# A change to a kernel

A Trainium2 kernel in Tile. Each change is traced through the code before it is run; then its result is given, and at the end why.

## The inputs

From the reference program:

~~~python
D_MODEL = 1024
BATCH = 1
SEQ = 512
DEPTH = 1
HEAD_DIM = 64
A_HEADS = 8
B_HEADS = 8
IDX_HEADS = 8
IDX_DIM = 64
DILATED_PATTERNS = ((128, 1), (512, 4), (2048, 16))
TOPK_MAX = 256
D_A = A_HEADS * HEAD_DIM
D_B = B_HEADS * HEAD_DIM
D_FF = ((8 * D_MODEL + 767) // 768) * 256
ROPE_THETA = 10000.0
RMS_EPS = 1e-6
BLOCK = 128
ATTN_SCALE = HEAD_DIM ** -0.5
IDX_SCALE = (IDX_DIM ** -0.5) * (IDX_HEADS ** -0.5)
IN_SPLITS = (D_A, D_A, D_A, D_B, HEAD_DIM, HEAD_DIM, IDX_HEADS * IDX_DIM, IDX_DIM, IDX_HEADS, D_MODEL, D_MODEL)
IN_OFFSETS = tuple(int(o) for o in np.cumsum(IN_SPLITS)[:-1])
D_IN = int(sum(IN_SPLITS))
kernel_name = 'hybrid_dilated_dsa_gated_block'
_drawn_inputs = setup_inputs
def setup_inputs(seed: int = 0) -> dict:
    key = jax.random.key(seed)
    ks = jax.random.split(key, 12)
    f32 = jnp.float32
    def dense(k, shape, fan_in):
        return jax.random.normal(k, shape, f32) * fan_in ** -0.5
    def gain(k, shape):
        return 1.0 + 0.02 * jax.random.normal(k, shape, f32)
    return {
        'x': jax.random.normal(ks[0], (BATCH, SEQ, D_MODEL), f32),
        'norm_mix': gain(ks[1], (DEPTH, D_MODEL)),
        'w_in': dense(ks[2], (DEPTH, D_MODEL, D_IN), D_MODEL),
        'w_up_a': dense(ks[3], (DEPTH, D_A, D_MODEL), D_A),
        'w_up_b': dense(ks[4], (DEPTH, D_B, D_MODEL), D_B),
        'w_out': dense(ks[5], (DEPTH, D_MODEL, D_MODEL), D_MODEL),
        'norm_ffn': gain(ks[6], (DEPTH, D_MODEL)),
        'w_gate': dense(ks[7], (DEPTH, D_MODEL, D_FF), D_MODEL),
        'w_up': dense(ks[8], (DEPTH, D_MODEL, D_FF), D_MODEL),
        'w_down': dense(ks[9], (DEPTH, D_FF, D_MODEL), D_FF),
        'norm_final': gain(ks[10], (D_MODEL,)),
    }
def setup_inputs(seed=0):
    import zlib
    import numpy as np
    out = dict(_drawn_inputs(seed))
    spreads = {}
    factors = {'norm_mix': 4.492, 'norm_ffn': 3.75, 'norm_final': 2.921}
    for name, (base, spread) in spreads.items():
        noise = np.random.default_rng([zlib.crc32(name.encode()), seed]).standard_normal(out[name].shape)
        drawn = base * np.exp(spread * noise) if base else spread * noise
        out[name] = __import__('jax').numpy.asarray(drawn.astype(out[name].dtype))
    for name, factor in factors.items():
        out[name] = (out[name] * factor).astype(out[name].dtype)
    return out
~~~

## The kernel

This version passes the check below.

~~~python
import math
from contextlib import ExitStack, contextmanager
import numpy as np
import concourse.bass as bass
import concourse.tile as tile
from concourse import mybir
from concourse._compat import with_exitstack
from concourse.masks import make_identity
F32 = mybir.dt.float32
F32R = mybir.dt.float32r
AF = mybir.ActivationFunctionType
ALU = mybir.AluOpType
P = 128
T = 512
D = 1024
KT = D // P
NB = T // P
HD = 64
NH = 8
DFF = 2816
NF = DFF // P
D_IN = 4808
TOPK = 128
EPS = 1e-6
NEG = -1.0e30
LOWEST = -3.0e38
ATTN_SCALE = HD ** -0.5
IDX_SCALE = (64 ** -0.5) * (8 ** -0.5)
QA, KA, VA, QB, KB, VB, QI, KI, WI, GA, GB = (
    0, 512, 1024, 1536, 2048, 2112, 2176, 2688, 2752, 2760, 3784)
@with_exitstack
def hybrid_block(ctx: ExitStack, tc: tile.TileContext, x, norm_mix, w_in, w_up_a, w_up_b, w_out,
                 norm_ffn, w_gate, w_up, w_down, norm_final, c_rope, c_mask, out):
    nc = tc.nc
    x2 = x.rearrange("b t d -> (b t) d")
    out2 = out.rearrange("b t d -> (b t) d")
    win, wua, wub, wo = w_in[0], w_up_a[0], w_up_b[0], w_out[0]
    wg, wu, wd = w_gate[0], w_up[0], w_down[0]
    const = ctx.enter_context(tc.tile_pool(name="const", bufs=1))
    kp = ctx.enter_context(tc.tile_pool(name="kp", bufs=1))
    small = ctx.enter_context(tc.tile_pool(name="small", bufs=4))
    at_stack = ExitStack()
    wp = at_stack.enter_context(tc.tile_pool(name="wp", bufs=1))
    ap = at_stack.enter_context(tc.tile_pool(name="ap", bufs=1))
    levels = {}
    @contextmanager
    def level(n):
        saved = tc.cur_priority
        tc.cur_priority = levels.get(n, 1000000 * n)
        try:
            yield
        finally:
            levels[n] = tc.cur_priority
            tc.cur_priority = saved
    def k2(dt=F32, name="k2"):
        return kp.tile([P, 512], dt, tag="k2", bufs=K2, name=name)
    K2 = 41
    RAW, WB = 5, 8
    RAW2, WB2 = 5, 8
    NFP = 12
    TKL = 4
    VAB = 3
    LOWB = 1
    PRE = 1
    PLO = [(0, 1)]
    PLOA = (1, 0, 1, 1)
    YB = 4
    DOTF = 1.5
    ident = const.tile([P, P], F32, name="ident")
    make_identity(nc, ident)
    warm = const.tile([P, 1], F32, name="warm")
    nc.scalar.activation(warm, ident[:, 0:1], AF.Sqrt)
    xs = []
    tc.cur_priority = 1000000
    def load_x(b):
        halves = []
        for h in range(2):
            t = k2(name=f"x_{b}_{h}")
            nc.sync.dma_start(t, x2[b * P:(b + 1) * P, h * 512:(h + 1) * 512])
            halves.append(t)
        return halves
    WMAX = 512
    cnt = [0]
    def chunk(src, cols, kts=KT, per=2, pool_lo=None):
        res = []
        n = sum(c for _, c in cols)
        sv = src.rearrange("(k p) c -> p k c", p=P)
        for k0 in range(0, kts, per):
            a = min(per, kts - k0)
            raw = wp.tile([P, WMAX], F32, tag="raw", bufs=RAW, name="raw")[:, :a * n].rearrange("p (a c) -> p a c", a=a)
            o = 0
            for c0, cn in cols:
                nc.sync.dma_start(raw[:, :, o:o + cn], sv[:, k0:k0 + a, c0:c0 + cn])
                o += cn
            hi = wp.tile([P, WMAX], F32R, tag="whi", bufs=WB, name="whi")[:, :a * n].rearrange("p (a c) -> p a c", a=a)
            lo = wp.tile([P, WMAX], F32R, tag="wlo", bufs=WB, name="wlo")[:, :a * n].rearrange("p (a c) -> p a c", a=a)
            nc.scalar.activation(hi, raw, AF.Copy)
            cnt[0] += 1
            who = pool_lo or PLO[0]
            eng = nc.gpsimd if who[cnt[0] % len(who)] else nc.vector
            eng.tensor_tensor(lo, raw, hi.bitcast(F32), op=ALU.subtract)
            for j in range(a):
                res.append((hi[:, j], lo[:, j]))
        return res
    def mm3(o, l, r, start, stop):
        nc.tensor.matmul(o, l[0], r[0], start=start, stop=False)
        nc.tensor.matmul(o, l[0], r[1], start=False, stop=False)
        nc.tensor.matmul(o, l[1], r[0], start=False, stop=stop)
    ps_stack = ExitStack()
    ps = ps_stack.enter_context(tc.tile_pool(name="ps", bufs=1, space=bass.MemoryType.PSUM))
    def acc(name="acc"):
        return ps.tile([P, 512], F32, tag="acc", bufs=3, name=name)
    def trp(name="tr"):
        return ps.tile([P, 512], F32, tag="tr", bufs=2, name=name)
    def sps(name="s"):
        return ps.tile([P, 512], F32, tag="s", bufs=3, name=name)
    gs = const.tile([16, P], F32, name="gs")
    nc.sync.dma_start(gs[0:8, :], norm_mix.rearrange("o (k p) -> (o k) p", p=P))
    nc.sync.dma_start(gs[8:16, :], norm_ffn.rearrange("o (k p) -> (o k) p", p=P))
    xs.append(load_x(0))
    W_I1 = chunk(win, [(QI, 256)], pool_lo=(0,))
    for b in range(1, NB):
        xs.append(load_x(b))
    rope = const.tile([P, NB, 2, HD], F32, name="rope")
    nc.sync.dma_start(rope, c_rope)
    gp = trp("gp")
    nc.tensor.transpose(gp[:, :16], gs, ident[:16, :16])
    gT = const.tile([P, 16], F32, name="gT")
    nc.vector.tensor_copy(gT, gp[:, :16])
    def rstd_of(ss, n, name, r=None):
        v = small.tile([P, n], F32, tag="rstd_v", name=f"{name}_v")
        nc.vector.tensor_scalar(v, ss, 1.0 / D, EPS, op0=ALU.mult, op1=ALU.add)
        s = small.tile([P, n], F32, tag="rstd_s", name=f"{name}_s")
        nc.scalar.activation(s, v, AF.Sqrt)
        r = const.tile([P, n], F32, name=f"{name}_r") if r is None else r
        nc.vector.reciprocal(s, s)
        t = small.tile([P, n], F32, tag="rstd_t", name=f"{name}_t")
        for i in range(2):
            if n == 1:
                nc.vector.scalar_tensor_tensor(t, s, v, s, op0=ALU.mult, op1=ALU.mult)
            else:
                nc.vector.tensor_tensor(t, s, s, op=ALU.mult)
                nc.vector.tensor_tensor(t, t, v, op=ALU.mult)
            nc.vector.tensor_scalar(t, t, -0.5, 1.5, op0=ALU.mult, op1=ALU.add)
            nc.vector.tensor_tensor(r if i else s, s, t, op=ALU.mult)
        return r
    def row_bcast(r, name, alloc, pool=None):
        p_ = alloc("rb")
        for b in range(NB):
            nc.tensor.transpose(p_[:, b * P:(b + 1) * P], r[:, b:b + 1].to_broadcast([P, P]), ident)
        t = pool.tile([P, 512], F32, name=name) if pool else k2(name=name)
        nc.vector.tensor_copy(t, p_)
        return t
    hT = [(k2(F32R, f"hTh{k}"), k2(F32R, f"hTl{k}")) for k in range(KT)]
    rs1 = const.tile([P, NB], F32, name="rs1")
    def load_hT(b):
        with level(0):
            turn_x(b)
        ssh = small.tile([P, 2], F32, name="ssh")
        for h in range(2):
            jk = ap.tile([P, 512], F32, tag="sm", bufs=4, name="junk")
            nc.scalar.activation(jk, xs[b][h], AF.Square, accum_out=ssh[:, h:h + 1])
        ss = small.tile([P, 1], F32, name="ss1")
        nc.vector.tensor_tensor(ss, ssh[:, 0:1], ssh[:, 1:2], op=ALU.add)
        rstd_of(ss, 1, f"rs1{b}", rs1[:, b:b + 1])
    def turn_x(b):
        for kk in range(0, KT, 4):
            p_ = (trp if b % 2 else sps)("xT")
            for j in range(4):
                k = kk + j
                nc.tensor.transpose(p_[:, j * P:(j + 1) * P], xs[b][k // 4][:, (k % 4) * P:(k % 4 + 1) * P], ident)
            for j in range(4):
                k = kk + j
                hi, lo = hT[k]
                nc.scalar.activation(hi[:, b * P:(b + 1) * P], p_[:, j * P:(j + 1) * P], AF.Copy, scale=gT[:, k:k + 1])
                nc.vector.scalar_tensor_tensor(lo[:, b * P:(b + 1) * P], p_[:, j * P:(j + 1) * P], gT[:, k:k + 1],
                                               hi[:, b * P:(b + 1) * P].bitcast(F32), op0=ALU.mult, op1=ALU.subtract)
    queue = []
    debt = [0.0]
    def fill(us):
        debt[0] += us
        with level(3):
            while queue and debt[0] > 0:
                cost, part = queue.pop(0)
                part()
                debt[0] -= cost
        if not queue:
            debt[0] = min(debt[0], 0.0)
    def drain(until=0):
        with level(3):
            while len(queue) > until:
                queue.pop(0)[1]()
        debt[0] = 0.0
    def proj_parts(get_w, n, b, done, alloc=None):
        p_ = []
        def part(k0):
            if k0 == 0:
                p_.append(acc("proj"))
            W = get_w()
            for k in range(k0, k0 + 4):
                hi, lo = hT[k]
                mm3(p_[0][:, :n], (hi[:, b * P:(b + 1) * P], lo[:, b * P:(b + 1) * P]), W[k], k == 0, k == KT - 1)
            if k0 + 4 == KT:
                done(p_[0])
        return [(12 * n / 2400, lambda k0=k0: part(k0)) for k0 in (0, 4)]
    def lazily(make):
        got = []
        def get():
            if not got:
                got.append(make())
            return got[0]
        return get
    def rope_to(z, src, nh, b):
        r = rs1[:, b:b + 1]
        s3 = src.rearrange("p (h d) -> p h d", d=HD)
        if nh <= 4:
            t1 = k2(name="t1")
            t1, t2 = t1[:, :nh * HD], t1[:, 256:256 + nh * HD]
        else:
            t1, t2 = k2(name="t1")[:, :nh * HD], k2(name="t2")[:, :nh * HD]
        t13 = t1.rearrange("p (h d) -> p h d", d=HD)
        t23 = t2.rearrange("p (h d) -> p h d", d=HD)
        C = rope[:, b, 0, :].unsqueeze(1).to_broadcast([P, nh, HD])
        Sn = rope[:, b, 1, 0:32].unsqueeze(1).to_broadcast([P, nh, 32])
        Sp = rope[:, b, 1, 32:64].unsqueeze(1).to_broadcast([P, nh, 32])
        nc.vector.scalar_tensor_tensor(t13, s3, r, C, op0=ALU.mult, op1=ALU.mult)
        nc.vector.scalar_tensor_tensor(t23[:, :, 0:32], s3[:, :, 32:64], r, Sn, op0=ALU.mult, op1=ALU.mult)
        nc.vector.scalar_tensor_tensor(t23[:, :, 32:64], s3[:, :, 0:32], r, Sp, op0=ALU.mult, op1=ALU.mult)
        nc.gpsimd.tensor_tensor(z, t1, t2, op=ALU.add)
    HALF = [slice(0, 64), slice(64, 128)]
    def heads_T(zs, slot, name):
        p_ = acc(name)
        for b in range(NB):
            nc.tensor.transpose(p_[:, b * P:(b + 1) * P], zs[b][:, slot * P:(slot + 1) * P], ident)
        return p_
    def queries_T(zs, slot, name):
        p_ = heads_T(zs, slot, name)
        q = [k2(F32R, f"{name}{h}") for h in range(2)]
        for h, (r, o) in enumerate((HALF, HALF[::-1])):
            nc.scalar.activation(q[h][r, :], p_[r, :], AF.Copy)
            nc.vector.tensor_tensor(q[h][o, :], p_[r, :], q[h][r, :].bitcast(F32), op=ALU.subtract)
        return q
    def key_T(zs, slot, name):
        p_ = heads_T(zs, slot, name)
        hi, lo = k2(F32R, name + "h"), k2(F32R, name + "l")
        nc.scalar.activation(hi, p_, AF.Copy)
        nc.vector.tensor_tensor(lo, p_, hi.bitcast(F32), op=ALU.subtract)
        return (hi, hi), lo
    def keys_T(zs, slot, name):
        p_ = heads_T(zs, slot, name)
        hi, lo = [k2(F32R, f"{name}{h}") for h in range(2)], k2(F32R, name + "l")
        for h, r in enumerate(HALF):
            nc.scalar.activation(hi[h][r, :], p_[r, :], AF.Copy)
            nc.scalar.activation(hi[h][HALF[1 - h], :], p_[r, :], AF.Copy)
            nc.vector.tensor_tensor(lo[r, :], p_[r, :], hi[h][r, :].bitcast(F32), op=ALU.subtract)
        return hi, lo
    def mqa_parts(base, get_w1, extra, res, tiles):
        n2 = 328 if extra == "wi" else 384
        zs = lazily(lambda: [k2(name=f"z1_{b}") for b in range(2)] + [k2(name=f"z2_{b}") for b in range(NB)])
        z1 = lambda b: zs()[b // 2][:, (b % 2) * 256:(b % 2 + 1) * 256]
        z2 = lambda b: zs()[2 + b][:, :384]
        get_w2 = lazily(lambda: chunk(win, [(base + 256, n2)], per=1))
        def done1(p_, b):
            rope_to(z1(b), p_[:, :256], 4, b)
        def done2(p_, b):
            rope_to(z2(b)[:, :320], p_[:, :320], 5, b)
            nc.gpsimd.tensor_copy(z2(b)[:, 320:384], z2(b)[:, 256:320])
            if extra == "wi":
                nc.vector.tensor_scalar(tiles[:, b, :], p_[:, 320:328], rs1[:, b:b + 1], IDX_SCALE, op0=ALU.mult, op1=ALU.mult)
            else:
                v = tiles()
                nc.scalar.activation(v[:, b, 0:64], p_[:, 320:384], AF.Copy, scale=rs1[:, b:b + 1])
                nc.vector.scalar_tensor_tensor(v[:, b, 64:128], p_[:, 320:384], rs1[:, b:b + 1],
                                               v[:, b, 0:64].bitcast(F32), op0=ALU.mult, op1=ALU.subtract)
        first = [proj_parts(get_w1, 256, b, lambda p_, b=b: done1(p_, b)) for b in range(NB)]
        second = [proj_parts(get_w2, n2, b, lambda p_, b=b: done2(p_, b)) for b in range(NB)]
        def turn(i, z, slot):
            return [(0.43, lambda: res.__setitem__(i, (queries_T if i else key_T)([z(b) for b in range(NB)], slot, f"mqa{i}")))]
        return (first, second, [turn(1, z1, 0), turn(2, z1, 1)], [turn(0, z2, 2), turn(3, z2, 0), turn(4, z2, 1)])
    va = {}
    def va_parts(c):
        get_w = lazily(lambda: chunk(win, [(VA + 256 * c, 256)]))
        def done(p_, b):
            for pr in (2 * c, 2 * c + 1):
                if b == 0:
                    va[pr] = ap.tile([P, NB, 2, P], F32R, tag="va", bufs=VAB, name=f"va{pr}")
                src = p_[:, pr % 2 * P:(pr % 2 + 1) * P].rearrange("p (s d) -> p s d", s=2)
                vh, vl = va[pr][:, b, :, 0:64], va[pr][:, b, :, 64:128]
                nc.scalar.activation(vh, src, AF.Copy, scale=rs1[:, b:b + 1])
                nc.vector.scalar_tensor_tensor(vl, src, rs1[:, b:b + 1], vh.bitcast(F32), op0=ALU.mult, op1=ALU.subtract)
        return [proj_parts(get_w, 256, b, lambda p_, b=b: done(p_, b)) for b in range(NB)]
    qkA = {}
    def qka_parts(pr):
        get_w = lazily(lambda: chunk(win, [(QA + P * pr, P), (KA + P * pr, P)]))
        zs = lazily(lambda: [k2(name=f"zA{b}") for b in range(2)])
        z = lambda b: zs()[b // 2][:, (b % 2) * 256:(b % 2 + 1) * 256]
        def turn():
            qkA[pr] = [turn([z(b) for b in range(NB)], s, f"qk{s}A{pr}") for s, turn in enumerate((queries_T, keys_T))]
        return ([proj_parts(get_w, 256, b, lambda p_, b=b: rope_to(z(b), p_[:, :256], 4, b)) for b in range(NB)],
                [(0.86, turn)])
    def gate_parts(base, c, store):
        get_w = lazily(lambda: chunk(win, [(base + c * 256, 256)]))
        def part(m, k0, p_):
            if k0 == 0:
                p_.append(acc("gate"))
            W = get_w()
            for k in range(k0, k0 + 2):
                l = (W[k][0][:, m * P:(m + 1) * P], W[k][1][:, m * P:(m + 1) * P])
                mm3(p_[0], l, hT[k], k == 0, k == KT - 1)
            if k0 + 2 == KT:
                t = k2(name="gate")
                nc.vector.tensor_tensor(t, p_[0], rb1[0], op=ALU.mult)
                nc.scalar.activation(t, t, AF.Tanh, scale=0.5)
                store.append(t)
        res = []
        for m in range(2):
            p_ = []
            res.append([(6 * 512 / 2400, lambda m=m, k0=k0, p_=p_: part(m, k0, p_)) for k0 in range(0, KT, 2)])
        return res
    def flat(*lists):
        return [x for l in lists for x in l]
    def qk(o, q, k, half, b, w):
        r = HALF[half]
        qs = slice(b * P, (b + 1) * P)
        return [(o[:, :w], q[half][:, qs], k[0][half][:, :w]), (o[:, :w], q[half][r, qs], k[1][r, :w])]
    def qk_units(units, name):
        tiles = [sps(name) for _ in units]
        mms = [qk(t, q, k, half, b, (b + 1) * P) for t, (q, k, half, b) in zip(tiles, units)]
        for i in range(2):
            for m in mms:
                nc.tensor.matmul(*m[i], start=i == 0, stop=i == 1)
        return tiles
    zero = const.tile([P, P], F32, name="zero")
    nc.gpsimd.memset(zero, 0.0)
    maskb = {0: const.tile([P, P], F32, name="maskb0")}
    nc.gpsimd.affine_select(out=maskb[0], in_=zero, compare_op=ALU.is_ge, fill=NEG, base=0,
                            pattern=[[-1, P]], channel_multiplier=1)
    top, cur = {}, {}
    def topk_rounds(r0, r1):
        for r in range(r0, r1):
            for b in (3, 2, 1):
                w = (b + 1) * P
                src = score[b] if r == 0 else cur[b]
                nc.vector.max(top[b][:, 8 * r:8 * r + 8], src[:, :w])
            if r < TOPK // 8 - 1:
                for b in (3, 2, 1):
                    w = (b + 1) * P
                    src = score[b] if r == 0 else cur[b]
                    nc.vector.match_replace(cur[b][:, :w], top[b][:, 8 * r:8 * r + 8], src[:, :w], LOWEST)
    def topk_mask(b):
        w = (b + 1) * P
        thr = top[b][:, TOPK - 1:TOPK]
        need = small.tile([P, 1], F32, name="need")
        e0 = ap.tile([P, TOPK], F32, tag="e0", bufs=1, name="e0")
        nc.vector.tensor_scalar(e0, top[b], thr, None, op0=ALU.is_equal, op1=ALU.add, accum_out=need)
        eq = ap.tile([P, 512], F32, tag="eq", bufs=1, name="eq")[:, :w]
        nc.vector.tensor_scalar(eq, score[b][:, :w], thr, None, op0=ALU.is_equal)
        cs = cur[b][:, :w]
        nc.vector.tensor_tensor_scan(cs, eq, eq, 0.0, op0=ALU.add, op1=ALU.bypass)
        nc.vector.scalar_tensor_tensor(eq, cs, need, eq, op0=ALU.is_le, op1=ALU.mult)
        nc.vector.scalar_tensor_tensor(eq, score[b][:, :w], thr, eq, op0=ALU.is_gt, op1=ALU.add)
        nc.vector.tensor_scalar(score[b][:, :w], eq, 1.0, -NEG, op0=ALU.subtract, op1=ALU.mult)
        maskb[b] = score[b]
    PTW = 3 * 384 + 512
    def pt_view(t, j0, n, c0, c):
        v = bass.AP(tensor=t.tensor, offset=t.offset + j0 * 384 + c0, ap=[t.ap[0], [384, n], [1, c]])
        return v
    class Head:
        def __init__(self, q, k, half, mask, v, store):
            self.q, self.k, self.half, self.mask, self.v, self.store = q, k, half, mask, v, store
            self.ph = self.pl = None
        def softmax(self, p_, b):
            w = (b + 1) * P
            sm = ap.tile([P, 512], F32, tag="sm", bufs=4, name="sm")[:, :w]
            st = small.tile([P, 3], F32, name="st", bufs=8)
            nc.vector.tensor_tensor_reduce(sm, p_[:, :w], self.mask(b), -ATTN_SCALE, 3.0e38, ALU.add, ALU.min, st[:, 0:1])
            nc.scalar.activation(sm, sm, AF.Exp, bias=st[:, 0:1], scale=-1.0, accum_out=st[:, 1:2])
            nc.vector.reciprocal(st[:, 2:3], st[:, 1:2])
            nc.gpsimd.tensor_scalar(sm, sm, st[:, 2:3], 1.0, op0=ALU.mult, op1=ALU.mult)
            return sm
        def turn(self, sm, b):
            if self.ph is None:
                self.ph = ap.tile([P, PTW], F32R, tag="pth", bufs=2, name="pth")
                self.pl = ap.tile([P, PTW], F32R, tag="ptl", bufs=2, name="ptl")
            t_ = trp("pT")
            for j in range(b + 1):
                nc.tensor.transpose(t_[:, j * P:(j + 1) * P], sm[:, j * P:(j + 1) * P], ident)
            oh = pt_view(self.ph, 0, b + 1, b * P, P)
            ol = pt_view(self.pl, 0, b + 1, b * P, P)
            t3 = t_[:, :(b + 1) * P].rearrange("p (j c) -> p j c", c=P)
            nc.scalar.activation(oh, t3, AF.Copy)
            nc.vector.tensor_tensor(ol, t3, oh.bitcast(F32), op=ALU.subtract)
        def values(self):
            y = sps("y")
            for j in range(NB):
                ph, pl = (t[:, j * 512:j * 384 + 512] for t in (self.ph, self.pl))
                v = self.v(j)
                if j == NB - 1:
                    nc.tensor.matmul(y[0:64, j * P:], v[:, 0:64], pl, start=False, stop=False)
                nc.tensor.matmul(y[:, j * P:], v, ph, start=j == 0, stop=j == NB - 1)
                if j < NB - 1:
                    nc.tensor.matmul(y[0:64, j * P:], v[:, 0:64], pl, start=False, stop=False)
            low = ap.tile([64, 512], F32, tag="low", bufs=LOWB, name="low")
            nc.scalar.activation(low, y[64:128, :], AF.Copy)
            nc.vector.tensor_tensor(self.store(), y[0:64, :], low, op=ALU.add)
    heads = {}
    turning, ready = [], []
    def attn_step(t, make, us):
        units = []
        for half, u in ((0, t), (1, t - 2)):
            if 0 <= u < 32:
                if u % 4 == 0:
                    heads[half] = make(u // 4, half)
                units.append((heads[half], 3 - u % 4))
        with level(2):
            if units:
                tiles = qk_units([(h.q, h.k, h.half, b) for h, b in units], "sc")
            for h in ready:
                h.values()
            ready.clear()
            new = [(h, h.softmax(p_, b), b) for (h, b), p_ in zip(units, tiles)] if units else []
            for h, sm, b in turning:
                h.turn(sm, b)
                if b == 0:
                    ready.append(h)
            turning[:] = new
        fill(us)
    def split(y):
        yh, yl = k2(F32R, "yh"), k2(F32R, "yl")
        nc.scalar.activation(yh, y, AF.Copy)
        nc.vector.tensor_tensor(yl, y, yh.bitcast(F32), op=ALU.subtract)
        return yh, yl
    yA, yB = {}, {}
    mA, mB, mT = [], [], []
    vb = lazily(lambda: ap.tile([P, NB, P], F32R, name="vb"))
    def head_of(pr, half):
        rows = HALF[half]
        def store():
            if half == 0:
                if pr < 4:
                    yA[pr] = kp.tile([P, 512], F32, tag="y", bufs=YB, name=f"A{pr}y")
                else:
                    yB[pr - 4] = ap.tile([P, 512], F32, tag="eq" if pr == 7 else "cur", bufs=1 if pr == 7 else 3, name=f"B{pr}y")
            return (yA[pr] if pr < 4 else yB[pr - 4])[rows, :]
        if pr < 4:
            q, k = qkA[pr]
            return Head(q, k, half, lambda b: lc[:, (3 - b) * P:], lambda j: va[pr][:, j, half], store)
        return Head(bT[pr - 3], bT[0], half, lambda b: maskb[b][:, :(b + 1) * P], lambda j: vb()[:, j], store)
    pe_order = ExitStack()
    pe_order.enter_context(tc.manual_schedule(engines={mybir.EngineType.PE}))
    wis = const.tile([P, NB, 8], F32, name="wis")
    idxT, bT = {}, {}
    first, second, turn1, turn2 = mqa_parts(QI, lambda: W_I1, "wi", idxT, wis)
    V0, (P0, TP0) = va_parts(0), qka_parts(0)
    load_hT(0)
    load_hT(1)
    queue += first[0]
    drain()
    load_hT(2)
    queue += first[1]
    drain()
    load_hT(3)
    queue += flat(first[2], first[3], second[0], turn1[0], second[1], turn1[1], second[2], second[3], V0[0], turn2[0], V0[1], turn2[1], turn2[2])
    drain()
    rb1 = [row_bcast(rs1, "rb1", acc)]
    lc = const.tile([P, 512], F32, name="lc")
    nc.sync.dma_start(lc, c_mask)
    queue += flat(V0[2], V0[3], *P0)
    score = {}
    for b in (3, 2, 1):
        w = (b + 1) * P
        score[b] = sc = ap.tile([P, 512], F32, tag="score", bufs=3, name=f"score{b}")
        for hp in range(4):
            for s, p_ in enumerate(qk_units([(idxT[1 + hp], idxT[0], s, b) for s in range(2)], "dots")):
                h = 2 * hp + s
                rl = ap.tile([P, 512], F32, tag="sm", bufs=4, name="relu")
                nc.scalar.activation(rl[:, :w], p_[:, :w], AF.Relu)
                if h == 0:
                    nc.vector.tensor_scalar(sc[:, :w], rl[:, :w], wis[:, b, h:h + 1], None, op0=ALU.mult)
                else:
                    nc.vector.scalar_tensor_tensor(sc[:, :w], rl[:, :w], wis[:, b, h:h + 1], sc[:, :w], op0=ALU.mult, op1=ALU.add)
            fill(DOTF)
        nc.gpsimd.affine_select(out=sc[:, b * P:w], in_=sc[:, b * P:w], compare_op=ALU.is_ge, fill=LOWEST, base=0,
                                pattern=[[-1, P]], channel_multiplier=1)
    drain()
    for b in (3, 2, 1):
        top[b] = const.tile([P, TOPK], F32, name=f"top{b}")
        cur[b] = ap.tile([P, 512], F32, tag="cur", bufs=3, name=f"cur{b}")
    with level(TKL):
        topk_rounds(0, TOPK // 8)
        for b in (3, 2, 1):
            topk_mask(b)
    PLO[0] = PLOA
    parts = []
    (P1, T1), (P2, T2), (P3, T3) = [qka_parts(pr) for pr in (1, 2, 3)]
    V1 = va_parts(1)
    first, second, turn1, turn2 = mqa_parts(QB, lazily(lambda: chunk(win, [(QB, 256)])), "vb", bT, vb)
    G = [gate_parts(base, c, store) for base, store in ((GA, mA), (GB, mB)) for c in range(4)]
    queue += flat(P1[0], TP0, P1[1], P1[2], P1[3], P2[0], T1, P2[1], P2[2], P2[3], P3[0], T2, P3[1], P3[2], P3[3], V1[0], T3, V1[1], V1[2], V1[3],
                  first[0], first[1], first[2], first[3], second[0], turn1[0], second[1], turn1[1], second[2], second[3], G[0][0], turn2[0], turn2[1], turn2[2], G[0][1])
    for g in G[1:]:
        queue += flat(*g)
    total = len(queue)
    until = {4: total - queue.index(T1[0]) - 1, 8: total - queue.index(T2[0]) - 1, 12: total - queue.index(T3[0]) - 1,
             16: total - queue.index(turn2[2][0]) - 1}
    drain(total - queue.index(P1[PRE][-1]) - 1)
    costs = sum(c for c, _ in queue[:len(queue) - until[16]])
    qa = costs / 16
    qb = sum(c for c, _ in queue[len(queue) - until[16]:]) / 18
    for t in range(36):
        if t in until and len(queue) > until[t]:
            drain(until[t])
        attn_step(t, head_of, qa if t < 16 else qb)
    with level(2):
        for h in ready:
            h.values()
    drain()
    pe_order.close()
    def up_tile(W, y, m, p_):
        for k in range(4):
            l = (W[k][0][:, m * P:(m + 1) * P], W[k][1][:, m * P:(m + 1) * P])
            mm3(p_, l, y[k], k == 0, k == 3)
        return p_
    at_stack.close()
    ps_stack.close()
    tc.cur_priority = 8000000
    ps2 = ctx.enter_context(tc.tile_pool(name="ps2", bufs=8, space=bass.MemoryType.PSUM))
    wp = ctx.enter_context(tc.tile_pool(name="wp2", bufs=1))
    fp = ctx.enter_context(tc.tile_pool(name="fp", bufs=1))
    RAW, WB = RAW2, WB2
    def acc(name="o"):
        return ps2.tile([P, 512], F32, tag="o", bufs=7, name=name)
    def acc8(name):
        return ps2.tile([P, 512], F32, tag="o8", bufs=1, name=name)
    PLO[0] = (0, 1)
    x1 = [load_x(b) for b in range(NB)]
    yA = [split(yA[i]) for i in range(4)]
    for c in range(4):
        U = chunk(wua, [(c * 256, 256)], kts=4)
        for j in range(2):
            t = mA[2 * c + j]
            u_ = up_tile(U, yA, j, acc("up"))
            nc.vector.scalar_tensor_tensor(t, t, 1.0, u_, op0=ALU.add, op1=ALU.mult)
    yB = [split(yB[i]) for i in range(4)]
    for c in range(4):
        U = chunk(wub, [(c * 256, 256)], kts=4)
        for j in range(2):
            m = 2 * c + j
            t, t2 = mA[m], mB[m]
            u_ = up_tile(U, yB, j, acc("up"))
            nc.vector.scalar_tensor_tensor(t2, t2, 1.0, u_, op0=ALU.add, op1=ALU.mult)
            nc.vector.tensor_tensor(t, t, t2, op=ALU.add)
            hi, lo = k2(F32R, f"mh{m}"), k2(F32R, f"ml{m}")
            nc.scalar.activation(hi, t, AF.Copy)
            nc.vector.tensor_tensor(lo, t, hi.bitcast(F32), op=ALU.subtract)
            mT.append((hi, lo))
    ssh2 = const.tile([P, NB, 2], F32, name="ssh2")
    h2 = []
    for h in range(2):
        W = chunk(wo, [(512 * h, 512)], per=1)
        po = [acc("x1") for b in range(NB)]
        for k in range(KT):
            for b in range(NB):
                mm3(po[b], (mT[k][0][:, b * P:(b + 1) * P], mT[k][1][:, b * P:(b + 1) * P]), W[k], k == 0, k == KT - 1)
        for b in range(NB):
            nc.vector.scalar_tensor_tensor(x1[b][h], po[b], 0.5, x1[b][h], op0=ALU.mult, op1=ALU.add)
        for k in range(4 * h, 4 * h + 4):
            t_ = acc("x1T")
            for b in range(NB):
                nc.tensor.transpose(t_[:, b * P:(b + 1) * P], x1[b][h][:, (k % 4) * P:(k % 4 + 1) * P], ident)
            hi, lo = k2(F32R, f"h2h{k}"), k2(F32R, f"h2l{k}")
            nc.scalar.activation(hi, t_, AF.Copy, scale=gT[:, 8 + k:9 + k])
            nc.vector.scalar_tensor_tensor(lo, t_, gT[:, 8 + k:9 + k], hi.bitcast(F32), op0=ALU.mult, op1=ALU.subtract)
            h2.append((hi, lo))
        for b in range(NB):
            jk = k2(name="junk")
            nc.scalar.activation(jk, x1[b][h], AF.Square, accum_out=ssh2[:, b, h:h + 1])
    ss2 = const.tile([P, NB], F32, name="ss2")
    nc.vector.tensor_tensor(ss2, ssh2[:, :, 0], ssh2[:, :, 1], op=ALU.add)
    rs2 = rstd_of(ss2, NB, "rs2")
    rb2 = row_bcast(rs2, "rb2", acc8, fp)
    gF = fp.tile([P, D], F32, name="gF")
    actT = []
    for f in range(0, NF, 2):
        G = []
        W = chunk(wg, [(f * P, 256)])
        for j in range(2):
            p_ = acc("g")
            for k in range(KT):
                mm3(p_, (W[k][0][:, j * P:(j + 1) * P], W[k][1][:, j * P:(j + 1) * P]), h2[k], k == 0, k == KT - 1)
            g = fp.tile([P, 512], F32, tag="g", bufs=3, name="g")
            nc.vector.tensor_tensor(g, p_, rb2, op=ALU.mult)
            nc.scalar.activation(g, g, AF.Silu)
            G.append(g)
        W = chunk(wu, [(f * P, 256)])
        for j in range(2):
            p_ = acc("u")
            for k in range(KT):
                mm3(p_, (W[k][0][:, j * P:(j + 1) * P], W[k][1][:, j * P:(j + 1) * P]), h2[k], k == 0, k == KT - 1)
            u = fp.tile([P, 512], F32, tag="u", bufs=2, name="u")
            nc.vector.tensor_tensor(u, p_, rb2, op=ALU.mult)
            nc.vector.tensor_tensor(u, u, G[j], op=ALU.mult)
            if f < NFP:
                hi, lo = fp.tile([P, 512], F32R, name=f"ah{f + j}"), fp.tile([P, 512], F32R, name=f"al{f + j}")
            else:
                hi, lo = [(kp.tile([P, 512], F32R, tag="y", bufs=YB, name=f"a{n}{f + j}") if f + j >= NF - 4 else k2(F32R, f"a{n}{f + j}")) for n in "hl"]
            nc.scalar.activation(hi, u, AF.Copy)
            nc.vector.tensor_tensor(lo, u, hi.bitcast(F32), op=ALU.subtract)
            actT.append((hi, lo))
    nc.sync.dma_start(gF, bass.AP(tensor=norm_final.tensor, offset=norm_final.offset, ap=[[0, P], [1, D]]))
    po = {(b, h): (acc8 if (b, h) == (0, 0) else acc)(f"o{b}{h}") for b in range(NB) for h in range(2)}
    LAST = 4
    W = {}
    for f in range(NF):
        for h in range(2):
            W[f, h] = chunk(wd[f * P:(f + 1) * P], [(512 * h, 512)], kts=1, per=1)[0]
        if f < NF - LAST:
            for b in range(NB):
                for h in range(2):
                    mm3(po[b, h], (actT[f][0][:, b * P:(b + 1) * P], actT[f][1][:, b * P:(b + 1) * P]), W[f, h], f == 0, False)
    for b in range(NB):
        ss = small.tile([P, 2], F32, name="ss3")
        for h in range(2):
            for f in range(NF - LAST, NF):
                mm3(po[b, h], (actT[f][0][:, b * P:(b + 1) * P], actT[f][1][:, b * P:(b + 1) * P]), W[f, h], False, f == NF - 1)
            o = x1[b][h]
            nc.vector.tensor_tensor(o, po[b, h], o, op=ALU.add)
            jk = fp.tile([P, 512], F32, tag="g", bufs=3, name="jk")
            nc.scalar.activation(jk, o, AF.Square, accum_out=ss[:, h:h + 1])
            nc.gpsimd.tensor_tensor(o, o, gF[:, h * 512:(h + 1) * 512], op=ALU.mult)
        ss3 = small.tile([P, 1], F32, name="ss3s")
        nc.vector.tensor_tensor(ss3, ss[:, 0:1], ss[:, 1:2], op=ALU.add)
        rs3 = rstd_of(ss3, 1, f"rs3_{b}")
        nc.vector.tensor_scalar(x1[b][0], x1[b][0], rs3, None, op0=ALU.mult)
        nc.sync.dma_start(out2[b * P:(b + 1) * P, 0:512], x1[b][0])
        nc.scalar.activation(x1[b][1], x1[b][1], AF.Copy, scale=rs3)
        nc.sync.dma_start(out2[b * P:(b + 1) * P, 512:1024], x1[b][1])
def _constants():
    half = HD // 2
    inv = (10000.0 ** (-np.arange(half) / half)).astype(np.float32)
    ang = np.arange(T, dtype=np.float32)[:, None] * inv[None, :]
    c, s = np.cos(ang.astype(np.float64)), np.sin(ang.astype(np.float64))
    tab = np.stack([np.concatenate([c, c], 1), np.concatenate([-s, s], 1)], 1).astype(np.float32)
    tab = np.ascontiguousarray(tab.reshape(NB, P, 2, HD).transpose(1, 0, 2, 3))
    d = 384 + np.arange(P)[:, None] - np.arange(512)[None, :]
    n = (d <= 128).astype(int) + (d % 4 == 0) + (d % 16 == 0)
    n[d < 0] = 0
    mask = np.where(n > 0, np.log(np.maximum(n, 1)) / ATTN_SCALE, NEG).astype(np.float32)
    return tab, mask
_INS = ['x', 'norm_mix', 'w_in', 'w_up_a', 'w_up_b', 'w_out', 'norm_ffn', 'w_gate', 'w_up', 'w_down', 'norm_final']
_OUTS = [((1, 512, 1024), 'float32')]
def kernel(**inputs):
    import concourse.bacc as _bacc
    from concourse.bass_utils import run_bass_kernel_spmd as _run
    nc = _bacc.Bacc("TRN2", target_bir_lowering=False, num_devices=1)
    arrays, args = {}, []
    c_rope, c_mask = _constants()
    given = {name: np.ascontiguousarray(inputs[name]) for name in _INS}
    given.update(c_rope=c_rope, c_mask=c_mask)
    for name, a in given.items():
        arrays[f"in_{name}"] = a
        args.append(nc.dram_tensor(f"in_{name}", a.shape, mybir.dt.from_np(a.dtype), kind="ExternalInput").ap())
    for i, (shape, dtype) in enumerate(_OUTS):
        args.append(nc.dram_tensor(f"out_{i}", shape, mybir.dt.from_np(np.dtype(dtype)), kind="ExternalOutput").ap())
    with tile.TileContext(nc) as tc:
        hybrid_block(tc, *args)
    r = _run(nc, [arrays], core_ids=[0])
    return r.results[0]["out_0"]
~~~

## The check

Each version is built for the chip and then run in the instruction-level simulator with its race detector on. The run must end, and the outputs must be finite and agree with the reference within bounds. A version can fail by a data race, a semaphore race, a deadlock, NaN or inf, wrong values, a read of memory that it has not written, or a refusal by the build. The simulator fills memory that was never written with NaN and refuses most reads of bytes that still belong to an earlier tile. Tile gives a tile its slot at its first write; tiles of one tag take their slots in the order in which the code first writes them, while other ready work may be reordered; a deadlock over slots is found when the kernel is built.

## Change 1, to the kernel above

~~~diff
--- before.py
+++ after.py
@@ -30,7 +30,7 @@
     0, 512, 1024, 1536, 2048, 2112, 2176, 2688, 2752, 2760, 3784)
 @with_exitstack
 def hybrid_block(ctx: ExitStack, tc: tile.TileContext, x, norm_mix, w_in, w_up_a, w_up_b, w_out,
-                 norm_ffn, w_gate, w_up, w_down, norm_final, c_rope, c_mask, out):
+                 norm_ffn, w_gate, w_up, w_down, norm_final, c_rope, c_ropeT, c_mask, out):
     nc = tc.nc
     x2 = x.rearrange("b t d -> (b t) d")
     out2 = out.rearrange("b t d -> (b t) d")
@@ -61,7 +61,8 @@
     TKL = 4
     VAB = 3
     LOWB = 1
-    PRE = 1
+    PRE = 3
+    RT1, RT2, RT3 = 1, 0, 0
     PLO = [(0, 1)]
     PLOA = (1, 0, 1, 1)
     YB = 4
@@ -121,8 +122,10 @@
     W_I1 = chunk(win, [(QI, 256)], pool_lo=(0,))
     for b in range(1, NB):
         xs.append(load_x(b))
-    rope = const.tile([P, NB, 2, HD], F32, name="rope")
+    rope = k2(name="rope").rearrange("p (b s d) -> p b s d", b=NB, s=2)
     nc.sync.dma_start(rope, c_rope)
+    ropeT = ap.tile([P, 2, 512], F32, name="ropeT")
+    nc.sync.dma_start(ropeT, c_ropeT)
     gp = trp("gp")
     nc.tensor.transpose(gp[:, :16], gs, ident[:16, :16])
     gT = const.tile([P, 16], F32, name="gT")
@@ -228,55 +231,104 @@
         nc.vector.scalar_tensor_tensor(t23[:, :, 32:64], s3[:, :, 0:32], r, Sp, op0=ALU.mult, op1=ALU.mult)
         nc.gpsimd.tensor_tensor(z, t1, t2, op=ALU.add)
     HALF = [slice(0, 64), slice(64, 128)]
+    HALF = [slice(0, 64), slice(64, 128)]
+    def queries(z, name):
+        q = [k2(F32R, f"{name}{h}") for h in range(2)]
+        for h, (r, o) in enumerate((HALF, HALF[::-1])):
+            nc.scalar.activation(q[h][r, :], z[r, :], AF.Copy)
+            nc.vector.tensor_tensor(q[h][o, :], z[r, :], q[h][r, :].bitcast(F32), op=ALU.subtract)
+        return q
+    def key_pair(z, name):
+        hi, lo = k2(F32R, name + "h"), k2(F32R, name + "l")
+        nc.scalar.activation(hi, z, AF.Copy)
+        nc.vector.tensor_tensor(lo, z, hi.bitcast(F32), op=ALU.subtract)
+        return (hi, hi), lo
+    def keys(z, name, heads=(0, 1)):
+        hi, lo = [None, None], k2(F32R, name + "l")
+        for h in heads:
+            r = HALF[h]
+            hi[h] = k2(F32R, f"{name}{h}")
+            nc.scalar.activation(hi[h][r, :], z[r, :], AF.Copy)
+            nc.scalar.activation(hi[h][HALF[1 - h], :], z[r, :], AF.Copy)
+            nc.vector.tensor_tensor(lo[r, :], z[r, :], hi[h][r, :].bitcast(F32), op=ALU.subtract)
+        return hi, lo
     def heads_T(zs, slot, name):
         p_ = acc(name)
         for b in range(NB):
             nc.tensor.transpose(p_[:, b * P:(b + 1) * P], zs[b][:, slot * P:(slot + 1) * P], ident)
         return p_
-    def queries_T(zs, slot, name):
-        p_ = heads_T(zs, slot, name)
-        q = [k2(F32R, f"{name}{h}") for h in range(2)]
-        for h, (r, o) in enumerate((HALF, HALF[::-1])):
-            nc.scalar.activation(q[h][r, :], p_[r, :], AF.Copy)
-            nc.vector.tensor_tensor(q[h][o, :], p_[r, :], q[h][r, :].bitcast(F32), op=ALU.subtract)
-        return q
-    def key_T(zs, slot, name):
-        p_ = heads_T(zs, slot, name)
-        hi, lo = k2(F32R, name + "h"), k2(F32R, name + "l")
-        nc.scalar.activation(hi, p_, AF.Copy)
-        nc.vector.tensor_tensor(lo, p_, hi.bitcast(F32), op=ALU.subtract)
-        return (hi, hi), lo
-    def keys_T(zs, slot, name):
-        p_ = heads_T(zs, slot, name)
-        hi, lo = [k2(F32R, f"{name}{h}") for h in range(2)], k2(F32R, name + "l")
-        for h, r in enumerate(HALF):
-            nc.scalar.activation(hi[h][r, :], p_[r, :], AF.Copy)
-            nc.scalar.activation(hi[h][HALF[1 - h], :], p_[r, :], AF.Copy)
-            nc.vector.tensor_tensor(lo[r, :], p_[r, :], hi[h][r, :].bitcast(F32), op=ALU.subtract)
-        return hi, lo
-    def mqa_parts(base, get_w1, extra, res, tiles):
-        n2 = 328 if extra == "wi" else 384
+    def slot_parts(get_w, m, done):
+        p_ = []
+        def part(k0):
+            if k0 == 0:
+                p_.append(acc("slot"))
+            W = get_w()
+            for k in range(k0, k0 + 2):
+                mm3(p_[0], (W[k][0][:, m * P:(m + 1) * P], W[k][1][:, m * P:(m + 1) * P]), hT[k], k == 0, k == KT - 1)
+            if k0 + 2 == KT:
+                done(p_[0])
+        return [(6 * 512 / 2400, lambda k0=k0: part(k0)) for k0 in range(0, KT, 2)]
+    def rope_T(p_):
+        raw, sw, z = k2(name="raw"), k2(name="sw"), k2(name="z")
+        nc.scalar.activation(raw, p_, AF.Copy)
+        for i in range(4):
+            o = i ^ 1
+            nc.scalar.dma_start(sw[32 * i:32 * i + 32, :], raw[32 * o:32 * o + 32, :])
+        (nc.vector if RT1 else nc.gpsimd).tensor_tensor(z, raw, ropeT[:, 0, :], op=ALU.mult)
+        (nc.vector if RT2 else nc.gpsimd).tensor_tensor(sw, sw, ropeT[:, 1, :], op=ALU.mult)
+        (nc.vector if RT3 else nc.gpsimd).tensor_tensor(z, z, sw, op=ALU.add)
+        return z
+    def idx_parts(get_w1, res, tiles):
         zs = lazily(lambda: [k2(name=f"z1_{b}") for b in range(2)] + [k2(name=f"z2_{b}") for b in range(NB)])
         z1 = lambda b: zs()[b // 2][:, (b % 2) * 256:(b % 2 + 1) * 256]
         z2 = lambda b: zs()[2 + b][:, :384]
-        get_w2 = lazily(lambda: chunk(win, [(base + 256, n2)], per=1))
+        get_w2 = lazily(lambda: chunk(win, [(QI + 256, 328)], per=1))
         def done1(p_, b):
             rope_to(z1(b), p_[:, :256], 4, b)
         def done2(p_, b):
             rope_to(z2(b)[:, :320], p_[:, :320], 5, b)
             nc.gpsimd.tensor_copy(z2(b)[:, 320:384], z2(b)[:, 256:320])
-            if extra == "wi":
-                nc.vector.tensor_scalar(tiles[:, b, :], p_[:, 320:328], rs1[:, b:b + 1], IDX_SCALE, op0=ALU.mult, op1=ALU.mult)
-            else:
-                v = tiles()
-                nc.scalar.activation(v[:, b, 0:64], p_[:, 320:384], AF.Copy, scale=rs1[:, b:b + 1])
-                nc.vector.scalar_tensor_tensor(v[:, b, 64:128], p_[:, 320:384], rs1[:, b:b + 1],
+            nc.vector.tensor_scalar(tiles[:, b, :], p_[:, 320:328], rs1[:, b:b + 1], IDX_SCALE, op0=ALU.mult, op1=ALU.mult)
+        first = [proj_parts(get_w1, 256, b, lambda p_, b=b: done1(p_, b)) for b in range(NB)]
+        second = [proj_parts(get_w2, 328, b, lambda p_, b=b: done2(p_, b)) for b in range(NB)]
+        def turn(i, z, slot):
+            return [(0.43, lambda: res.__setitem__(i, (queries if i else key_pair)(heads_T([z(b) for b in range(NB)], slot, f"idx{i}"), f"idx{i}")))]
+        return (first, second, [turn(1, z1, 0), turn(2, z1, 1)], [turn(0, z2, 2), turn(3, z2, 0), turn(4, z2, 1)])
+    def mqa_parts(res):
+        ws = [lazily(lambda c=c: chunk(win, [(QB + 256 * c, 256)])) for c in range(2)] + [lazily(lambda: chunk(win, [(KB, 128)], per=4))]
+        def done_q(i, p_):
+            res[1 + i] = queries(rope_T(p_), f"qB{i}")
+        def done_kv(p_):
+            z = k2(name="kv")
+            nc.scalar.activation(z, p_, AF.Copy)
+            sw = k2(name="sw")
+            for i in range(2):
+                nc.scalar.dma_start(sw[32 * i:32 * i + 32, :], z[32 - 32 * i:64 - 32 * i, :])
+            kz = k2(name="z")
+            r = HALF[0]
+            nc.vector.tensor_tensor(kz[r, :], z[r, :], ropeT[r, 0, :], op=ALU.mult)
+            nc.vector.tensor_tensor(sw[r, :], sw[r, :], ropeT[r, 1, :], op=ALU.mult)
+            nc.vector.tensor_tensor(kz[r, :], kz[r, :], sw[r, :], op=ALU.add)
+            hi, lo = k2(F32R, "kBh"), k2(F32R, "kBl")
+            for o in HALF:
+                nc.scalar.activation(hi[o, :], kz[r, :], AF.Copy)
+            for o in HALF:
+                nc.vector.tensor_tensor(lo[o, :], kz[r, :], hi[r, :].bitcast(F32), op=ALU.subtract)
+            res[0] = (hi, hi), lo
+            kv.append(z)
+        def turn_v():
+            t_ = acc("vT")
+            for b in range(NB):
+                nc.tensor.transpose(t_[:, b * HD:(b + 1) * HD], kv[0][HALF[1], b * P:(b + 1) * P], ident[HALF[1], HALF[1]])
+            v = vb()
+            for b in range(NB):
+                src = t_[:, b * HD:(b + 1) * HD]
+                nc.scalar.activation(v[:, b, 0:64], src, AF.Copy, scale=rs1[:, b:b + 1])
+                nc.vector.scalar_tensor_tensor(v[:, b, 64:128], src, rs1[:, b:b + 1],
                                                v[:, b, 0:64].bitcast(F32), op0=ALU.mult, op1=ALU.subtract)
-        first = [proj_parts(get_w1, 256, b, lambda p_, b=b: done1(p_, b)) for b in range(NB)]
-        second = [proj_parts(get_w2, n2, b, lambda p_, b=b: done2(p_, b)) for b in range(NB)]
-        def turn(i, z, slot):
-            return [(0.43, lambda: res.__setitem__(i, (queries_T if i else key_T)([z(b) for b in range(NB)], slot, f"mqa{i}")))]
-        return (first, second, [turn(1, z1, 0), turn(2, z1, 1)], [turn(0, z2, 2), turn(3, z2, 0), turn(4, z2, 1)])
+        kv = []
+        return ([slot_parts(ws[2], 0, done_kv)] +
+                [slot_parts(ws[i // 2], i % 2, lambda p_, i=i: done_q(i, p_)) for i in range(4)], [(0.43, turn_v)])
     va = {}
     def va_parts(c):
         get_w = lazily(lambda: chunk(win, [(VA + 256 * c, 256)]))
@@ -292,12 +344,10 @@
     qkA = {}
     def qka_parts(pr):
         get_w = lazily(lambda: chunk(win, [(QA + P * pr, P), (KA + P * pr, P)]))
-        zs = lazily(lambda: [k2(name=f"zA{b}") for b in range(2)])
-        z = lambda b: zs()[b // 2][:, (b % 2) * 256:(b % 2 + 1) * 256]
-        def turn():
-            qkA[pr] = [turn([z(b) for b in range(NB)], s, f"qk{s}A{pr}") for s, turn in enumerate((queries_T, keys_T))]
-        return ([proj_parts(get_w, 256, b, lambda p_, b=b: rope_to(z(b), p_[:, :256], 4, b)) for b in range(NB)],
-                [(0.86, turn)])
+        qkA[pr] = {}
+        def done(m, p_):
+            qkA[pr][m] = (keys if m else queries)(rope_T(p_), f"qk{m}A{pr}")
+        return [slot_parts(get_w, m, lambda p_, m=m: done(m, p_)) for m in range(2)]
     def gate_parts(base, c, store):
         get_w = lazily(lambda: chunk(win, [(base + c * 256, 256)]))
         def part(m, k0, p_):
@@ -443,15 +493,15 @@
                     yB[pr - 4] = ap.tile([P, 512], F32, tag="eq" if pr == 7 else "cur", bufs=1 if pr == 7 else 3, name=f"B{pr}y")
             return (yA[pr] if pr < 4 else yB[pr - 4])[rows, :]
         if pr < 4:
-            q, k = qkA[pr]
+            q, k = qkA[pr][0], qkA[pr][1]
             return Head(q, k, half, lambda b: lc[:, (3 - b) * P:], lambda j: va[pr][:, j, half], store)
         return Head(bT[pr - 3], bT[0], half, lambda b: maskb[b][:, :(b + 1) * P], lambda j: vb()[:, j], store)
     pe_order = ExitStack()
     pe_order.enter_context(tc.manual_schedule(engines={mybir.EngineType.PE}))
     wis = const.tile([P, NB, 8], F32, name="wis")
     idxT, bT = {}, {}
-    first, second, turn1, turn2 = mqa_parts(QI, lambda: W_I1, "wi", idxT, wis)
-    V0, (P0, TP0) = va_parts(0), qka_parts(0)
+    first, second, turn1, turn2 = idx_parts(lambda: W_I1, idxT, wis)
+    V0, P0 = va_parts(0), qka_parts(0)
     load_hT(0)
     load_hT(1)
     queue += first[0]
@@ -463,7 +513,9 @@
     queue += flat(first[2], first[3], second[0], turn1[0], second[1], turn1[1], second[2], second[3], V0[0], turn2[0], V0[1], turn2[1], turn2[2])
     drain()
     rb1 = [row_bcast(rs1, "rb1", acc)]
-    lc = const.tile([P, 512], F32, name="lc")
+    for i in range(2):
+        nc.gpsimd.tensor_tensor(ropeT[:, i, :], ropeT[:, i, :], rb1[0], op=ALU.mult)
+    lc = ap.tile([P, 512], F32, name="lc")
     nc.sync.dma_start(lc, c_mask)
     queue += flat(V0[2], V0[3], *P0)
     score = {}
@@ -491,19 +543,17 @@
         for b in (3, 2, 1):
             topk_mask(b)
     PLO[0] = PLOA
-    parts = []
-    (P1, T1), (P2, T2), (P3, T3) = [qka_parts(pr) for pr in (1, 2, 3)]
+    P1, P2, P3 = [qka_parts(pr) for pr in (1, 2, 3)]
     V1 = va_parts(1)
-    first, second, turn1, turn2 = mqa_parts(QB, lazily(lambda: chunk(win, [(QB, 256)])), "vb", bT, vb)
+    B, TV = mqa_parts(bT)
     G = [gate_parts(base, c, store) for base, store in ((GA, mA), (GB, mB)) for c in range(4)]
-    queue += flat(P1[0], TP0, P1[1], P1[2], P1[3], P2[0], T1, P2[1], P2[2], P2[3], P3[0], T2, P3[1], P3[2], P3[3], V1[0], T3, V1[1], V1[2], V1[3],
-                  first[0], first[1], first[2], first[3], second[0], turn1[0], second[1], turn1[1], second[2], second[3], G[0][0], turn2[0], turn2[1], turn2[2], G[0][1])
-    for g in G[1:]:
+    queue += flat(*P1, *P2, *P3, *V1, *B, TV)
+    for g in G:
         queue += flat(*g)
     total = len(queue)
-    until = {4: total - queue.index(T1[0]) - 1, 8: total - queue.index(T2[0]) - 1, 12: total - queue.index(T3[0]) - 1,
-             16: total - queue.index(turn2[2][0]) - 1}
-    drain(total - queue.index(P1[PRE][-1]) - 1)
+    until = {t: total - queue.index(part) - 1 for t, part in ((3, P1[1][-1]), (7, P2[1][-1]), (11, P3[1][-1]), (15, TV[0]))}
+    until[16] = until[15]
+    drain(total - queue.index(P1[0][PRE]) - 1)
     costs = sum(c for c, _ in queue[:len(queue) - until[16]])
     qa = costs / 16
     qb = sum(c for c, _ in queue[len(queue) - until[16]:]) / 18
@@ -641,12 +691,13 @@
     ang = np.arange(T, dtype=np.float32)[:, None] * inv[None, :]
     c, s = np.cos(ang.astype(np.float64)), np.sin(ang.astype(np.float64))
     tab = np.stack([np.concatenate([c, c], 1), np.concatenate([-s, s], 1)], 1).astype(np.float32)
+    tabT = np.ascontiguousarray(np.tile(tab.transpose(2, 1, 0), (2, 1, 1)))
     tab = np.ascontiguousarray(tab.reshape(NB, P, 2, HD).transpose(1, 0, 2, 3))
     d = 384 + np.arange(P)[:, None] - np.arange(512)[None, :]
     n = (d <= 128).astype(int) + (d % 4 == 0) + (d % 16 == 0)
     n[d < 0] = 0
     mask = np.where(n > 0, np.log(np.maximum(n, 1)) / ATTN_SCALE, NEG).astype(np.float32)
-    return tab, mask
+    return tab, tabT, mask
 _INS = ['x', 'norm_mix', 'w_in', 'w_up_a', 'w_up_b', 'w_out', 'norm_ffn', 'w_gate', 'w_up', 'w_down', 'norm_final']
 _OUTS = [((1, 512, 1024), 'float32')]
 def kernel(**inputs):
@@ -654,9 +705,9 @@
     from concourse.bass_utils import run_bass_kernel_spmd as _run
     nc = _bacc.Bacc("TRN2", target_bir_lowering=False, num_devices=1)
     arrays, args = {}, []
-    c_rope, c_mask = _constants()
+    c_rope, c_ropeT, c_mask = _constants()
     given = {name: np.ascontiguousarray(inputs[name]) for name in _INS}
-    given.update(c_rope=c_rope, c_mask=c_mask)
+    given.update(c_rope=c_rope, c_ropeT=c_ropeT, c_mask=c_mask)
     for name, a in given.items():
         arrays[f"in_{name}"] = a
         args.append(nc.dram_tensor(f"in_{name}", a.shape, mybir.dt.from_np(a.dtype), kind="ExternalInput").ap())
~~~

### Trace

1. Hunks, in order.
- The signature gains `c_ropeT`. `PRE` goes 1→3, and `RT1..RT3` are added.
- `rope` moves from `const` to a `k2` slot. `ropeT` [P,2,512] is added in `ap`.
- New helpers: `queries`, `key_pair`, `keys`, `slot_parts` (tag `acc`) and `rope_T` (three `k2` tiles, four ACT-queue DMAs).
- `mqa_parts` splits into `idx_parts` and a transposed B path (`done_kv`, `turn_v`). `qka_parts` now projects transposed.
- `ropeT` is scaled by `rb1`, and `lc` moves to `ap`.
- The queue, `until` and `drain` are rebuilt. The host adds `tabT`.

2. Host table. `tab` is (512,2,64), so `transpose(2,1,0)` gives (64,2,512) and the tile by (2,1,1) gives (128,2,512), matching `ropeT`. Row d holds cos, then −s for d<32 and +s for d≥32. `given.update` order rope, ropeT, mask equals the signature order. The `rope` view is 4·2·64 = 512 columns, exactly one `k2` tile. Consistent.

3. SBUF space; the sum is near the limit, so bytes per partition, with 32-byte padding.
- `const`: ident 512, warm 32, gs 512, gT 64, rs1 32, zero 512, maskb0 512, wis 128, top 1536, ssh2 32, ss2 32, rs2 32, rs3 128 = 4064.
- `kp`: 41·2048 + 4·2048 = 92160.
- `small`: eight tags of 4·32 plus st 8·32 = 1280.
- `wp`: (5+8+8)·2048 = 43008.
- `ap`: sm 8192, va 12288, score 6144, cur 6144, e0 512, eq 2048, pth and ptl 26624, low 2048, vb 2048 = 66048; with ropeT 4096 and lc 2048 it is 72192.
- Total 212704. The Trainium skill's SBUF page leaves about 224−16 = 208 KiB, which is about 212,800. It fits by about 100 bytes. The later phase lost 4 KiB of `const`.

4. Is the rope algebra right? In `rope_T`, sw rows 32i come from raw rows 32(i^1): 0←32, 32←0, 64←96, 96←64. Then z = raw·cos + sw·(∓s). The token scale enters by `ropeT[:, i, :] * rb1[0]`, traced after all four `load_hT` and before P0 is queued. No user of `ropeT` precedes it, and its load precedes it. Values agree with the old `rope_to`.

5. The B key/value slot. `chunk(win, [(KB, 128)], per=4)` gives a·n = 512 = `WMAX`. Columns 2048..2175 are K then V, so p_ rows 0:64 are K and 64:128 are V. `done_kv` writes and reads only rows 0:64 of sw and kz; sw rows 0:32 come from z 32:64, and rows 32:64 from z 0:32. hi and lo get both halves, as `qk` needs. Nothing unwritten is read.

6. `turn_v`: the input is kv[0][64:128, 128 columns], the identity is [64:128, 64:128], and the output is [128,64] at columns 64b. Contraction is 64 rows starting at partition 64 for both operands, so the row position agrees. The diagonal block is an identity. V is then scaled by `rs1[:, b]` per token. vb columns 0:64 and 64:128 are both written for each b.

7. Vector operands. The VectorE page warns about two SBUF inputs in different quadrants. `queries`: z[r] and q[h][r] share r; only the output is at o. `keys`: z[r] with hi[h][r]. `done_kv`: kz[0:64] with hi[0:64], output at o. All start together. GpSimd reads raw, sw, z, ropeT and rb1, all SBUF; PSUM is taken by ACT first. Legal.

8. Queue arithmetic. Each part costs 1.28. After the drain through `P1[0][3]`, before the gates: 4 + 8 + 8 + 8 + 20 = 48 parts plus 0.43, which is 61.87; qa = 3.867. Cumulative pops: t=0: 4; t=1: 7; t=3: 13; t=6: 22; t=8: 28; t=12: 40; t=14: 46; t=15 drains to TV. P1 is done by t=0, P2 (12) by t=3, P3 (20) by t=6, V1 (28) by t=8. The heads begin at t=4, 8 and 12, and pr=2 reads va at t=13. bT and vb are complete before t=16. No name is read before it exists.

9. Slots of tag `va`, three of them. V1's first block finishes at part 22, so va[2] and va[3] are first written in the t=6 fill. va[0] is still read by pr 0, half 1: u = 0..3 at t = 2..5, turn at 6, `values` at 7. So va[3] waits for a PE matmul that comes later in code. Is that a cycle? PE order is manual: V1[0]'s last matmul is the end of fill 6, then step 7 runs `qk_units` and then `values`, before the next fill. Those need qkA[1], the step 6 turn, and s banks freed by earlier softmax. None reads va[3]. The blocked write holds one of three `acc` banks, and no `acc` is needed before `values`. Ready level 2 ACT and DVE work may pass the blocked level 3 copy. The wait resolves; no cycle.

10. `k2`, 41 slots, at tight points in code order.
- Start: x 8 + hT 16 + rope 1 = 25, with index tiles added as x leaves; later at most hT 16 + rope 1 + zs 6 + idxT 10 + temporaries 2 = 35.
- P0 during scores: 16 + 10 + rb1 1 + 5 + up to 6 temporaries = 38.
- t=3: 16 + 1 + qkA 0,1,2 at 15 + 6 temporaries = 38.
- t=6: qkA[0] was last used at t=5; 32 + 6 = 38.
- t=9: 32 + kv, sw, kz, hi, lo = 37.
- t=15: 16 + 1 + 5 + 11 + 3 = 36.
- Gates: a tile about every 1.1 steps while bT pairs leave; near t=34 about 16 + 1 + 4 + 16 = 37.

All are within 41, and each release needs only earlier code.

11. Weights: whi has 8 slots. A 256-wide chunk takes 4 and is held across both m; the next takes 4; KB takes 2. `acc` has 3 and one is open at a time. In `rope_T` each DMA reads raw after the ACT copy, and the operations that read sw follow the DMAs; Tile emits those waits, and slot reuse waits for all accessors. Unordered access finds no place.

12. `until` uses `queue.index` on tuples with distinct lambdas, taken before the drain, so counts from the end stay right; `until[16]` equals `until[15]`. `kv` is bound before any part runs.

13. Weighing: the riskiest new access is the va[3] write at t=6 against va[0]. It is closed by `for h in ready: h.values()` preceding `fill(us)` in step 7, with nothing there depending on va[3]. Next is the space margin of about 100 bytes. No fault was found, so the forecast is that the version passes.

Verdict before the run: it passes the check (chance of passing: 85 in 100).

### Result

The version passed the check.

## Why change 1 passed

A near version deadlocked:

~~~text
DeadlockException: Deadlock detected!
Tile va3_1639 (needed by I-1640, InstActivation from kernel.py::341) is waiting for a slot of tag 'va' of pool 'ap' (bufs=3); all of that tag's slots are held by va0_714, va1_717, va2_1636.
Tile whi_2037 (needed by I-2039, InstActivation from kernel.py::98) is waiting for a slot of tag 'whi' (without tag= or offset=, a tile's tag is its name) of pool 'wp' (bufs=8); all of that tag's slots are held by whi_1562, whi_1568, whi_1574, whi_1580, whi_1806, whi_1813, whi_1820, whi_1827.
[cut]
~~~

From that version to this one:

~~~diff
--- before.py
+++ after.py
@@ -548,9 +548,9 @@
     B, TV = mqa_parts(bT)
     G = [gate_parts(base, c, store) for base, store in ((GA, mA), (GB, mB)) for c in range(4)]
-    queue += flat(*P1, *P2, *V1, *P3, *B, TV)
+    queue += flat(*P1, *P2, *P3, *V1, *B, TV)
     for g in G:
         queue += flat(*g)
     total = len(queue)
-    until = {t: total - queue.index(part) - 1 for t, part in ((3, P1[1][-1]), (7, V1[3][-1]), (11, P3[1][-1]), (15, TV[0]))}
+    until = {t: total - queue.index(part) - 1 for t, part in ((3, P1[1][-1]), (7, P2[1][-1]), (11, P3[1][-1]), (15, TV[0]))}
     until[16] = until[15]
     drain(total - queue.index(P1[0][PRE]) - 1)
~~~

The deciding place is tag `va`, with `bufs=VAB` = 3. `va[3]` needs the slot of `va[0]`, last read by `values` of pair 0, half 1, at t=7. Each evacuation in `va_parts(1)` writes `va[3]`. PE runs in code order under `tc.manual_schedule`, and `acc` has three banks.

`flat(*P1, *P2, *P3, *V1, *B, TV)` keeps this safe. With qa = 3.867 and 1.28 per part, 22 parts are popped by t=6. V1 starts at part 21, so only V1[0] precedes step 7. One `acc` bank is held, and step 7 runs `values` before `fill(us)` pops V1[1].

In the near version V1 started at part 13. By the same arithmetic V1[0] and V1[1] end in the t=4 fill, V1[2] in t=5, and V1[3] asks for a fourth `acc` bank in t=5. PE stops before the `values` that would free `va0`. The message names that wait: `va3_1639`, with the slots held by `va0_714`, `va1_717`, `va2_1636`. Its printed part does not name the PE wait on `acc`, so that link is likely; the `whi_2037` wait is likely a consequence. The moved `until` entry for 7 adds no pops in either version.

The rule comes from the slot statement under "The check" and from the code. The near version gave no program.

On a chip. No chip run of this version is shown, and a pass in the simulator leaves that open.

The trace in hindsight. Step 9 decided it: it found the blocked write of `va[3]`, set it at part 22 in the t=6 fill, and showed that one held `acc` bank leaves PE free to reach `values` at t=7. Step 8's counts support it: 4 + 8 + 8 parts put V1[0] at parts 21 and 22. The code corrects two details. Step 7 says that GpSimd reads raw; with `RT1` = 1 that multiply runs on `nc.vector`, and it is still legal. Step 10 places the tiles of `done_kv` at t=9; by step 8's counts 31 parts are popped by t=9, so part 32, which calls `done_kv`, runs in the t=10 fill, after the last use of `qkA[1]`, and 37 is too high. The pass settles the doubt of step 3, where 212704 of about 212,800 bytes leaves about 100, and shows that the 41 slots of `k2` suffice, without confirming each count of step 10. Step 13 quotes `h.values()` before `fill(us)`; the near diff leaves that order alone, so the queue order with step 8's counts is what separates the two versions.

To carry over. When queued work is reordered under a manual PE order, find the step at which each reused slot is freed, and count how many PSUM banks the blocked evacuations hold before PE reaches that step.
